# A change to a kernel

A Trainium2 kernel in Tile. Each change is traced through the code before it is run; then its result is given, and at the end why.

## The inputs

From the reference program:

~~~python
D_MODEL = 1024
BATCH = 1
SEQ = 512
DEPTH = 1
DEC_BATCH = 1
DEC_SEQ = 1024
PAST_LEN = 128
HEAD_DIM = 64
HEADS_PER_GROUP = 8
ATTN_PATTERNS = ((128, 1), (512, 4), (2048, 16))
N_GROUPS = len(ATTN_PATTERNS)
N_ATTN_HEADS = N_GROUPS * HEADS_PER_GROUP
ATTN_WIDTH = N_ATTN_HEADS * HEAD_DIM
ATTN_OUT = HEADS_PER_GROUP * HEAD_DIM
SGU_WIDTH = D_MODEL
CHUNK = 128
SGU_GROUPS = 8
SGU_GROUP_DIM = SGU_WIDTH // SGU_GROUPS
D_FF = 4 * D_MODEL
IN_COLS = 3 * ATTN_WIDTH + 2 * SGU_WIDTH + 2 * D_MODEL
EPS = 1e-6
MASK_VALUE = -1e30
kernel_name = "gated_dilated_attn_sgu_encoder"
_drawn_inputs = setup_inputs
def setup_inputs(seed: int = 0) -> dict:
    key = jax.random.key(seed)
    ks = jax.random.split(key, 16)
    f32 = jnp.float32
    def normal(k, shape, scale):
        return jax.random.normal(k, shape, f32) * scale
    return {
        "x_prompt": normal(ks[0], (BATCH, SEQ, D_MODEL), 1.0),
        "x_sample": normal(ks[1], (DEC_BATCH, DEC_SEQ, D_MODEL), 1.0),
        "g_mix": 1.0 + normal(ks[2], (DEPTH, D_MODEL), 0.02),
        "w_in": normal(ks[3], (DEPTH, D_MODEL, IN_COLS), D_MODEL ** -0.5),
        "w_s": normal(ks[4], (DEPTH, SGU_GROUPS, CHUNK, CHUNK), CHUNK ** -0.5),
        "b_s": 1.0 + normal(ks[5], (DEPTH, SGU_GROUPS, CHUNK), 0.02),
        "g_sgu": 1.0 + normal(ks[6], (DEPTH, SGU_WIDTH), 0.02),
        "w_branch_a": normal(ks[7], (DEPTH, ATTN_OUT, D_MODEL), ATTN_OUT ** -0.5),
        "w_branch_b": normal(ks[8], (DEPTH, SGU_WIDTH, D_MODEL), SGU_WIDTH ** -0.5),
        "w_out": normal(ks[9], (DEPTH, D_MODEL, D_MODEL), D_MODEL ** -0.5),
        "g_mlp": 1.0 + normal(ks[10], (DEPTH, D_MODEL), 0.02),
        "w_up": normal(ks[11], (DEPTH, D_MODEL, D_FF), D_MODEL ** -0.5),
        "w_down": normal(ks[12], (DEPTH, D_FF, D_MODEL), D_FF ** -0.5),
        "g_final": 1.0 + normal(ks[13], (D_MODEL,), 0.02),
    }
def setup_inputs(seed=0):
    import zlib
    import numpy as np
    out = dict(_drawn_inputs(seed))
    spreads = {}
    factors = {'g_mix': 4.095, 'b_s': 29.71, 'g_sgu': 29.545, 'g_mlp': 15.338, 'g_final': 7.541}
    for name, (base, spread) in spreads.items():
        noise = np.random.default_rng([zlib.crc32(name.encode()), seed]).standard_normal(out[name].shape)
        drawn = base * np.exp(spread * noise) if base else spread * noise
        out[name] = __import__('jax').numpy.asarray(drawn.astype(out[name].dtype))
    for name, factor in factors.items():
        out[name] = (out[name] * factor).astype(out[name].dtype)
    return out
~~~

## The kernel

This version passes the check below. Parts that the changes do not touch are left out, as marked.

~~~python
from contextlib import ExitStack
import numpy as np
import concourse.bass as bass
import concourse.tile as tile
from concourse import mybir
from concourse._compat import with_exitstack
from concourse.masks import make_identity
F32 = mybir.dt.float32
F32R = mybir.dt.float32r
I32 = mybir.dt.int32
AF = mybir.ActivationFunctionType
ALU = mybir.AluOpType
PSUM = bass.MemoryType.PSUM
DRAM = bass.MemoryType.DRAM
P = 128
DM = 1024
KB = DM // P
NTOK = 1536
NT = NTOK // P
NCH = NTOK // 512
SEQS = ((0, 512), (512, 1024))
NG = 3
HPG = 8
NPAIR = HPG // 2
DIL = (1, 4, 16)
RAD = 64
DFF = 4096
EPS = 1e-6
BIG = 1e30
ROW = 2 * 64 + 4
N_SPLIT, N_RAW = 5, 3
QT = 2
STEPS = 76 / 36
XSTEP = 4
# ... lines 35 to 40 stand in the diff
    band = np.empty((2, P, HPG, 256), np.float32)
    rel = np.abs(np.arange(256)[None] - RAD - np.arange(P)[:, None])
    for g in range(2):
        for h in range(HPG):
            d = slopes[g, h] * (DIL[g] * rel).astype(np.float32)
            band[g, :, h] = np.where(rel <= RAD, d, np.float32(BIG))
    blk = np.empty((2, P, HPG, P), np.float32)
    i = np.arange(P)
    for s, ln in enumerate((32, 64)):
        rel = np.abs(i[None] - i[:, None])
        ok = (i[None] // ln == i[:, None] // ln) & (rel <= RAD)
        for h in range(HPG):
            d = slopes[2, h] * (DIL[2] * rel).astype(np.float32)
            blk[s, :, h] = np.where(ok, d, np.float32(BIG))
    return band, blk
class Group:
    def __init__(self, g):
        d = DIL[g]
        self.chunks = []
        self.tiles = []
        at = {}
        def chunk(c0, n):
            if (c0, n) not in at:
                at[c0, n] = len(self.chunks)
                self.chunks.append((c0, n))
            return at[c0, n]
        for base, S in SEQS:
            L = S // d
            if L < P:
                for c0 in range(base, base + S, P):
                    self.tiles.append((c0, c0, P, 0, [(chunk(c0, P), 0, P)]))
                continue
            for s0 in range(base, base + S, L):
                for c0 in range(s0, s0 + L, P):
                    k0, k1 = max(s0, c0 - RAD), min(s0 + L, c0 + P + RAD)
                    if L == P:
                        cuts = [s0, s0 + L]
                    else:
                        cuts = [s0] + list(range(s0 + RAD, s0 + L, P)) + [s0 + L]
                    cs = [
                        (chunk(a, b - a), a - k0, b - a)
                        for a, b in zip(cuts[:-1], cuts[1:])
                        if a >= k0 and b <= k1
                    ]
                    assert sum(n for _, _, n in cs) == k1 - k0
                    self.tiles.append((c0, k0, k1 - k0, k0 - (c0 - RAD), cs))
        assert len(self.tiles) == NT
@with_exitstack
def encoder_kernel(ctx: ExitStack, tc: tile.TileContext, a):
    nc = tc.nc
    groups = [Group(g) for g in range(NG)]
    w_in = a["w_in"][0]
    x_rows = [a["x_prompt"][0][i * P:(i + 1) * P, :] for i in range(4)]
    x_rows += [a["x_sample"][0][i * P:(i + 1) * P, :] for i in range(8)]
    y_rows = [a["y_prompt"][0][i * P:(i + 1) * P, :] for i in range(4)]
# ... lines 96 to 109 stand in the diff
        return pool.tile([P, 512], F32, tag="acc", name="acc", bufs=bufs)
    def tp_tile():
        return ps.tile([P, 512], F32, tag="tp", name="tp", bufs=2)
    def split(hi, lo, src, eng=nc.vector):
        nc.scalar.copy(hi, src)
        eng.tensor_sub(lo, src, hi.bitcast(F32))
    def weight(src, k, pair=None, eng=nc.vector):
        raw = wp.tile([P, 512], F32, tag="raw", name="raw", bufs=N_RAW).rearrange("p (k n) -> p k n", k=k)
        nc.sync.dma_start(out=raw, in_=src.rearrange("(k p) n -> p k n", p=P))
        if pair is None:
            pair = (wp.tile([P, 512], F32R, tag=s, name=s, bufs=N_SPLIT) for s in ("hi", "lo"))
        hi, lo = (t.rearrange("p (k n) -> p k n", k=k) for t in pair)
        split(hi, lo, raw, eng)
        return hi, lo
    def stationary(src, col, nk):
        return [weight(src[i * 512:(i + 1) * 512, col:col + P], 4) for i in range(nk // 4)]
    def product(out, terms):
        for _ in product_steps(out, terms):
            pass
    def product_steps(out, terms):
        n = len(terms)
        for i, ((sh, sl), (mh, ml)) in enumerate(terms):
            nc.tensor.matmul(out, sh, mh, start=i == 0, stop=False)
            nc.tensor.matmul(out, sh, ml, start=False, stop=False)
            nc.tensor.matmul(out, sl, mh, start=False, stop=i == n - 1)
            yield
    def feature_terms(w, act):
        return [
            (tuple(x[:, k, :] for x in wi), tuple(x[:, k, :] for x in ai))
            for wi, ai in zip(w, act) for k in range(4)
        ]
    def token_terms(act, t, w):
        c = (t % 4) * P
        return [
            (tuple(x[:, k % 4, c:c + P] for x in act[k // 4]), w(k)) for k in range(KB)
        ]
    def resident():
        return [
            tuple(res.tile([P, 4, 512], F32R, tag="res", name=f"res_{s}") for s in "hl")
            for _ in range(2)
        ]
    def rstd_of(parts):
        v = small.tile([P, 1], F32, tag="rs_v", name="rs_v")
        u = small.tile([P, 1], F32, tag="rs_u", name="rs_u")
        iy = small.tile([P, 1], I32, tag="rs_y", name="rs_y")
        nc.vector.scalar_tensor_tensor(
            out=v, in0=parts[:, 0:1], scalar=0.5 * EPS, in1=parts[:, 1:2], op0=ALU.add, op1=ALU.add)
        nc.vector.tensor_scalar(iy, v.bitcast(I32), 1, None, op0=ALU.logical_shift_right)
        nc.vector.tensor_scalar(iy, iy, -1.0, float(0x5F3759DF - 0x400000 - 2 ** 31), op0=ALU.mult, op1=ALU.add)
        y = iy.bitcast(F32)
        for _ in range(3):
            nc.vector.scalar_tensor_tensor(out=u, in0=y, scalar=y, in1=v, op0=ALU.mult, op1=ALU.mult)
            nc.vector.scalar_tensor_tensor(out=y, in0=u, scalar=-1.5, in1=y, op0=ALU.add, op1=ALU.mult)
        return y
    def row_parts(name="parts"):
        return small.tile([P, 2], F32, tag="parts", name=name, bufs=4)
    def square_sum(out, src, pool):
        junk = pool.tile([P, 512], F32, tag="junk", name="junk", bufs=1)
        nc.scalar.activation(junk, src, AF.Square, scale=HALF_MEAN, accum_out=out)
    def normed(out, src, rstd, g):
        nc.vector.scalar_tensor_tensor(out=out, in0=src, scalar=rstd, in1=g, op0=ALU.mult, op1=ALU.mult)
    def load_g(t, src):
        nc.gpsimd.dma_start(out=t, in_=src.partition_broadcast(P))
    def to_features(src, act, t):
        col = (t % 4) * P
        for b0, (hi, lo) in enumerate(act):
            pt = tp_tile()
            for b in range(4):
# ... lines 178 to 184 stand in the diff
        vpool = ph.enter_context(tc.tile_pool(name="vs", bufs=1))
        g_mix, g_sgu = (vpool.tile([P, DM], F32, name=n) for n in ("g_mix", "g_sgu"))
        load_g(g_mix, a["g_mix"][0])
        vs = vpool.tile([P, NT, DM], F32, name="vs")
        vparts = vpool.tile([P, NT, 2], F32, name="vparts")
        def load_x(t):
            raw = vpool.tile([P, 1024], F32, tag="x", name="x", bufs=2)
            parts = row_parts()
            for i in range(2):
                cols = slice(i * 512, (i + 1) * 512)
                eng = (nc.scalar, nc.sync)[i] if t == 0 else nc.gpsimd
                eng.dma_start(out=raw[:, cols], in_=x_rows[t][:, cols])
                if t == 0 and i:
                    junk = vpool.tile([P, 512], F32, tag="junk", name="junk", bufs=1)
                    nc.vector.tensor_tensor_reduce(
                        out=junk, in0=raw[:, cols], in1=raw[:, cols], scale=0.5 / DM, scalar=0.0,
                        op0=ALU.mult, op1=ALU.add, accum_out=parts[:, i:i + 1])
                else:
                    square_sum(parts[:, i:i + 1], raw[:, cols], vpool)
            rstd = rstd_of(parts)
            for i in range(2):
                cols = slice(i * 512, (i + 1) * 512)
                normed(raw[:, cols], raw[:, cols], rstd, g_mix[:, cols])
            return raw
        def x_features(t, raw):
            to_features(raw, hT[t // 4], t)
        with ExitStack() as ph_w:
            more = ph_w.enter_context(tc.tile_pool(name="w_vs", bufs=1))
            def extra(k):
                if k % 2:
                    return [more.tile([P, 512], F32R, tag=s, name=f"vs_{s}", bufs=4) for s in ("hi", "lo")]
            x_features(0, load_x(0))
            load_g(g_sgu, a["g_sgu"][0])
            for ch in range(2):
                cols = slice(ch * 512, (ch + 1) * 512)
                w = [
                    weight(w_in[k * P:(k + 1) * P, C_VS + ch * 512:C_VS + (ch + 1) * 512], 1, extra(k),
                           nc.vector if ch or k >= KP else nc.gpsimd)
                    for k in range(KB)
                ]
                for t in range(NT):
                    more_x = ch == 0 and t + 1 < NT
                    if more_x:
                        raw = load_x(t + 1)
                    acc = acc_tile()
                    steps = product_steps(acc, token_terms(hT[t // 4], t, lambda k: tuple(x[:, 0, :] for x in w[k])))
# ... lines 231 to 236 left out
                    v = vs[:, t, cols]
                    nc.scalar.activation(v, acc, AF.Gelu)
                    square_sum(vparts[:, t, ch:ch + 1], v, vpool)
                    if ch:
                        normed(vs[:, t, :], vs[:, t, :], rstd_of(vparts[:, t, :]), g_sgu)
        up = ph.enter_context(tc.tile_pool(name="u", bufs=1))
        def mix_tokens(g, n, u, wsT, bs):
            mix = tp_tile()
# ... lines 245 to 248 left out
            nc.vector.tensor_add(
                t3, mix.rearrange("p (c t) -> p c t", c=4), bs[:, None, :].to_broadcast([P, 4, P]))
# ... lines 251 to 254 left out
        for g in range(KB):
            ws = up.tile([P, P], F32, tag="ws", name="ws")
            nc.sync.dma_start(out=ws, in_=a["w_s"][0][g])
            bs = up.tile([P, P], F32, tag="bs", name="bs", bufs=2)
            nc.sync.dma_start(out=bs, in_=a["b_s"][0][g].partition_broadcast(P))
            pt = tp_tile()
            nc.tensor.transpose(pt[:, :P], ws, ident)
            wsT = up.tile([P, P], F32, tag="wsT", name="wsT", bufs=2)
            nc.vector.tensor_copy(wsT, pt[:, :P])
            w = stationary(w_in, C_U + g * P, KB)
            for n in range(NCH):
                acc = acc_tile()
                product(acc, feature_terms(w, hT[n]))
                u = up.tile([P, 512], F32, tag="u", name="u", bufs=3)
                nc.scalar.activation(u, acc, AF.Gelu)
                todo.append((g, n, u, wsT, bs))
                if len(todo) > 1:
                    mix_tokens(*todo.pop(0))
        mix_tokens(*todo.pop())
    with ExitStack() as ph:
        ap = ph.enter_context(tc.tile_pool(name="att", bufs=2))
        ps_att = ph.enter_context(tc.tile_pool(name="ps_att", bufs=1, space=PSUM))
        def ordered(g, dst, acc, n, first=0):
# ... lines 278 to 282 left out
            o = dst[:, base - first:base - first + S].rearrange("p (r l) -> p l r", l=L)[:, l0:l0 + 512 // d, :]
            return o, acc.rearrange("p (l r) -> p l r", r=d)
        def head_rows(h):
            return slice(h * 64, (h + 1) * 64)
        def project(w, evacuate, chunks, between=()):
            for n in chunks:
                acc = acc_tile()
                yield from product_steps(acc, feature_terms(w, hT[n]))
                yield from between
                between = ()
                evacuate(acc, n)
        def pair_steps(pairs):
            late = ()
            for g, p, found in pairs:
                c = (g * HPG + 2 * p) * 64
                found["table"] = load_table(g, p)
                kS = ap.tile([P, 2, NTOK], F32R, tag="kS", name="kS")
                qT = ap.tile([P, NTOK], F32, tag="qT", name="qT")
                v = ap.tile([P, 16, P], F32, tag="v", name="v")
                def evacuate_keys(acc, n):
                    for h in range(2):
                        o, i = ordered(g, kS[:, h, :], acc, n)
                        own, other = head_rows(h), head_rows(1 - h)
                        nc.scalar.copy(o[own], i[own])
                        nc.vector.tensor_sub(o[other], i[own], o[own].bitcast(F32))
                wk = stationary(w_in, C_K + c, KB)
                wq = stationary(w_in, C_Q + c, KB)
                yield from project(wk, evacuate_keys, range(NCH), late)
                wv = stationary(w_in, C_V + c, KB)
                yield from project(
                    wq, lambda acc, n: nc.scalar.mul(*ordered(g, qT, acc, n), -0.125), range(NCH))
                found.update(kS=kS, qT=qT, v=v)
                late = ()
                for base, S in SEQS:
                    vT = ap.tile([P, 1024], F32, tag="vT", name="vT", bufs=1)
                    yield from project(
                        wv, lambda acc, n: nc.scalar.copy(*ordered(g, vT, acc, n, base)),
# ... lines 320 to 322 left out
        def load_table(g, p):
            hs = slice(2 * p, 2 * p + 2)
# ... lines 325 to 333 left out
        def values(g, vT, v, base, S):
            chunks = groups[g].chunks
            for want in (P, RAD):
                ids = [i for i, (_, n) in enumerate(chunks) if n == want and base <= chunks[i][0] < base + S]
                for j in range(0, len(ids), 4):
                    part = ids[j:j + 4]
                    pt = tp_tile()
                    for q, i in enumerate(part):
                        c0, n = chunks[i]
                        nc.tensor.transpose(pt[:n, q * P:(q + 1) * P], vT[:, c0 - base:c0 - base + n], ident)
                    slot = place[g][part[0]]
                    nc.vector.tensor_copy(
                        v[:want, slot:slot + len(part), :],
                        pt[:want, :len(part) * P].rearrange("p (c f) -> p c f", f=P))
                    yield
        place = []
# ... lines 350 to 370 stand in the diff
            else:
                seq, rr = scr[512:1536, :].rearrange("(l j r) c -> r l j c", j=8, r=2), 2
# ... lines 373 to 379 stand in the diff
                self.g, self.p, self.ti, self.found = g, p, ti, found
                self.c0, self.k0, self.kn, self.off, self.cs = groups[g].tiles[ti]
            def split_queries(self):
                if self.ti % QT:
                    return
                tiles = groups[self.g].tiles
                assert all(tiles[self.ti + i][0] == self.c0 + i * P for i in range(QT))
                q2 = ap.tile([P, 2, 2, QT * P], F32R, tag="q2", name="q2")
                self.found["q2", self.ti] = q2
                for h in range(2):
                    own, other = head_rows(h), head_rows(1 - h)
                    src = self.found["qT"][own, self.c0:self.c0 + QT * P]
                    nc.scalar.copy(q2[own, h, 0, :], src)
                    nc.scalar.copy(q2[other, h, 0, :], src)
                    for rows in (own, other):
                        nc.vector.tensor_sub(q2[rows, h, 1, :], src, q2[own, h, 0, :].bitcast(F32))
            def scores(self):
                j, kn, found = self.ti % 4, self.kn, self.found
                if j == 0:
                    found["stg", self.ti // 4] = ap.tile([P, 4, ROW], F32, tag="stg", name="stg")
                stg = found["stg", self.ti // 4]
                q2, qi = found["q2", self.ti - self.ti % QT], self.ti % QT
                ss = []
                for h in range(2):
                    s = ps_att.tile([P, 512], F32, tag="s", name="s", bufs=2)
                    for part in range(2):
                        nc.tensor.matmul(
                            s[:, :kn], q2[:, h, part, qi * P:(qi + 1) * P],
                            found["kS"][:, h, self.k0:self.k0 + kn], start=part == 0, stop=part == 1)
                    ss.append(s)
                self.pr = pr = ap.tile([P, 2, 256], F32, tag="pr", name="pr", bufs=3)
                for h in range(2):
                    if self.g < 2:
                        tab = found["table"][:, h, self.off:self.off + kn]
                    else:
                        tab = found["table"][:, 0 if self.ti < 4 else 1, h, :]
                    low = stg[:, j, 128 + h:129 + h]
# ... lines 417 to 423 stand in the diff
                pt = tp_tile()
                self.pT = ap.tile([P, 512], F32, tag="pT", name="pT", bufs=2)
                self.at = {}
                q = 0
                for want in (P, RAD):
                    q0 = q
                    for ci, (_, r0, n) in enumerate(self.cs):
                        if n != want:
                            continue
                        for h in range(2):
                            nc.tensor.transpose(pt[:n, q * P:(q + 1) * P], self.pr[:, h, r0:r0 + n], ident)
                            self.at[ci, h] = q
                            q += 1
                    if q > q0:
                        nc.vector.tensor_copy(self.pT[:want, q0 * P:q * P], pt[:want, q0 * P:q * P])
            def outputs(self):
                j, found = self.ti % 4, self.found
                if j == 0:
                    found["o"] = ps_att.tile([P, 512], F32, tag="o", name="o", bufs=1)
                o = found["o"]
                for h in range(2):
                    for ci, (cid, _, n) in enumerate(self.cs):
                        q = self.at[ci, h]
                        nc.tensor.matmul(
                            o[:, (2 * j + h) * 64:(2 * j + h + 1) * 64], self.pT[:n, q * P:(q + 1) * P],
                            found["v"][:n, place[self.g][cid], h * 64:(h + 1) * 64],
                            start=ci == 0, stop=ci == len(self.cs) - 1)
                if j == 3:
# ... lines 452 to 457 stand in the diff
        AHEAD = {"split_queries": 3, "scores": 2, "outputs": 0, "transposes": 1}
        todo = 0
        for step in range(-3, len(units)):
            while step + 3 < len(units) and "qT" not in units[step + 3].found:
                next(work)
            for stage, ahead in AHEAD.items():
# ... lines 464 to 477 stand in the diff
        fp = ph.enter_context(tc.tile_pool(name="gates", bufs=20))
        rp = ph.enter_context(tc.tile_pool(name="rows", bufs=1))
        def half_tile(name):
            return fp.tile([P, 512], F32, tag="half", name=name)
        def merge_attention(t):
            r = rp.tile([P, NG, NPAIR, ROW], F32, tag="rows", name="rows")
            for g in range(NG):
                nc.sync.dma_start(out=r[:, g], in_=o_scr[g][t * P:(t + 1) * P])
            low = r[:, :, :, 128:130]
            den = r[:, :, :, 130:132]
            m = small.tile([P, NPAIR, 2], F32, tag="m", name="m")
            nc.vector.tensor_tensor(out=m, in0=low[:, 0], in1=low[:, 1], op=ALU.min)
# ... lines 490 to 504 left out
            for g in range(NG):
                dst = (tmp if g else att).rearrange("p (q h c) -> p q h c", q=NPAIR, h=2)
                nc.vector.tensor_mul(
                    dst, r[:, g, :, 0:128].rearrange("p q (h c) -> p q h c", h=2),
                    e[:, g, :, :, None].to_broadcast([P, NPAIR, 2, 64]))
# ... lines 510 to 512 left out
        for n in range(NCH):
            sig = {}
            attT = tuple(resident2(f"att_{s}") for s in "hl")
            for i in range(2 * KB):
                s, m = divmod(i, KB)
                if i % 3 == 0 and i < 12:
                    att = merge_attention(4 * n + i // 3)
                w = stationary(w_in, (C_GB, C_GA)[s] + m * P, KB)
                acc = acc_tile()
                product(acc, feature_terms(w, hT[n]))
                sig[s, m] = half_tile("sig")
                nc.scalar.activation(sig[s, m], acc, AF.Sigmoid)
                if i % 3 == 2 and i < 12:
                    to_features(att, [attT], 4 * n + i // 3)
            sgu = resident()
            for k in range(KB):
# ... lines 529 to 531 left out
                split(hi[:, k % 4, :], lo[:, k % 4, :], raw)
            for m in range(KB):
                w = stationary(a["w_branch_a"][0], m * P, 4)
                acc = acc_tile()
                product(acc, feature_terms(w, [attT]))
                nc.vector.tensor_mul(sig[1, m], acc, sig[1, m])
            for m in range(KB):
                w = stationary(a["w_branch_b"][0], m * P, KB)
                acc = acc_tile()
                product(acc, feature_terms(w, sgu))
                nc.vector.tensor_mul(sig[0, m], acc, sig[0, m])
                nc.vector.tensor_add(sig[0, m], sig[0, m], sig[1, m])
            hT[n] = resident()
# ... lines 545 to 552 stand in the diff
        xt = pp.tile([P, DM], F32, name=f"x1_{t}")
        nc.scalar.dma_start(out=xt, in_=x_rows[t])
# ... lines 555 to 562 stand in the diff
        spare = []
        for k in (range(KB), (6, 7, 0, 1, 2, 3, 4, 5))[ch]:
            pair = None
            if len(w) >= (0, 2)[ch] and len(w) < (6, 8)[ch]:
                if not spare:
                    r = resident2("w_out")
                    spare = [(r[:, 0, :], r[:, 1, :]), (r[:, 2, :], r[:, 3, :])]
                pair = spare.pop(0)
            w[k] = weight(a["w_out"][0][k * P:(k + 1) * P, cols], 1, pair)
        late = None
        for t in range(NT):
            acc = acc_tile()
            terms = token_terms(hT[t // 4], t, lambda k: tuple(x[:, 0, :] for x in w[k]))
            steps = product_steps(acc, [terms[k] for k in w])
            for _ in range(HSTEP):
                next(steps)
            if late:
                h_features(*late)
            for _ in steps:
                pass
# ... lines 583 to 644 stand in the diff
def kernel(**inputs):
    import concourse.bacc as bacc
    from concourse.bass_utils import run_bass_kernel_spmd
    nc = bacc.Bacc("TRN2", target_bir_lowering=False, num_devices=1)
    given = {name: np.ascontiguousarray(inputs[name]) for name in _INS}
    given["band"], given["blk"] = bias_tables()
    arrays, aps = {}, {}
    for name, v in given.items():
        arrays[f"in_{name}_dram"] = v
        aps[name] = nc.dram_tensor(f"in_{name}_dram", v.shape, mybir.dt.from_np(v.dtype), kind="ExternalInput").ap()
    for name, shape in _OUTS:
        aps[name] = nc.dram_tensor(f"out_{name}_dram", shape, F32, kind="ExternalOutput").ap()
# ... lines 657 to 659 left out
    return tuple(r.results[0][f"out_{name}_dram"] for name, _ in _OUTS)
~~~

## The check

Each version is built for the chip and then run in the instruction-level simulator with its race detector on. The run must end, and the outputs must be finite and agree with the reference within bounds. A version can fail by a data race, a semaphore race, a deadlock, NaN or inf, wrong values, a read of memory that it has not written, or a refusal by the build. The simulator fills memory that was never written with NaN and refuses most reads of bytes that still belong to an earlier tile. Tile gives a tile its slot at its first write; tiles of one tag take their slots in the order in which the code first writes them, while other ready work may be reordered; a deadlock over slots is found when the kernel is built.

## Change 1, to the kernel above

~~~diff
--- before.py
+++ after.py
@@ -35,6 +35,11 @@
 KP = 4
 HSTEP = 8
 HALF_MEAN = (0.5 / DM) ** 0.5
+SUMS = ("q5", "q7", "q6", "q4")
+FORMS = ("p1", "p2", "q3", "q4", "q5", "q6", "q7")
+GT = NTOK // 2
+HT = GT // 2
+SUM_ROWS = 8
 C_Q, C_K, C_V, C_U, C_VS, C_GA, C_GB = 0, 1536, 3072, 4608, 5632, 6656, 7680
 def bias_tables():
     slopes = (2.0 ** (-8.0 * np.arange(1, 25) / 24)).astype(np.float32).reshape(NG, HPG)
@@ -96,14 +101,19 @@
     y_rows += [a["y_sample"][0][i * P:(i + 1) * P, :] for i in range(8)]
     const = ctx.enter_context(tc.tile_pool(name="const", bufs=1))
     dram = ctx.enter_context(tc.tile_pool(name="dram", bufs=1, space=DRAM))
-    ps = ctx.enter_context(tc.tile_pool(name="ps", bufs=1, space=PSUM))
+    early = ctx.enter_context(ExitStack())
+    ps = early.enter_context(tc.tile_pool(name="ps", bufs=1, space=PSUM))
     small = ctx.enter_context(tc.tile_pool(name="small", bufs=4))
-    res = ctx.enter_context(tc.tile_pool(name="res", bufs=12))
     wp = ctx.enter_context(tc.tile_pool(name="w", bufs=1))
+    res = early.enter_context(tc.tile_pool(name="res", bufs=12, side="right"))
     ident = const.tile([P, P], F32, name="ident")
     make_identity(nc, ident)
     o_scr = [dram.tile([NTOK, NPAIR, ROW], F32, name=f"o_scr{g}") for g in range(NG)]
     sgu_scr = [dram.tile([P, NTOK], F32, name=f"sgu_scr{k}") for k in range(KB)]
+    h2_scr = dram.tile([KB, P, NTOK], F32, name="h2_scr")
+    x1_scr = dram.tile([NTOK, DM], F32, name="x1_scr")
+    up_sums = {k: dram.tile([DM // 2, DFF // 2], F32, name=f"up_{k}") for k in SUMS}
+    down_sums = {k: dram.tile([DFF // 2, DM // 2], F32, name=f"down_{k}") for k in SUMS}
     acc_from = []
     def acc_tile():
         pool, bufs = acc_from[-1]
@@ -178,7 +188,7 @@
                 nc.tensor.transpose(pt[:, b * P:(b + 1) * P], src[:, (4 * b0 + b) * P:(4 * b0 + b + 1) * P], ident)
             v = pt.rearrange("p (b t) -> p b t", b=4)
             split(hi[:, :, col:col + P], lo[:, :, col:col + P], v)
-    ph1 = ctx.enter_context(ExitStack())
+    ph1 = early.enter_context(ExitStack())
     acc_from.append((ph1.enter_context(tc.tile_pool(name="ps1", bufs=1, space=PSUM)), 3))
     hT = [resident() for n in range(NCH)]
     with ExitStack() as ph:
@@ -350,21 +360,24 @@
         for g in range(NG):
             order = sorted(range(len(groups[g].chunks)), key=lambda i: (-groups[g].chunks[i][1], i))
             place.append({i: s for s, i in enumerate(order)})
+        last_of = {}
+        def put(dst, src):
+            last_of["pool"] = nc.gpsimd.dma_start(out=dst, in_=src)
         def store_rows(g, p, quad, stg):
             scr = o_scr[g][:, p, :]
             d = DIL[g]
             if g == 0:
                 dst = scr[quad * 512:(quad + 1) * 512, :].rearrange("(j t) c -> t j c", j=4)
-                nc.gpsimd.dma_start(out=dst, in_=stg)
+                put(dst, stg)
                 return
             if g == 1:
                 if quad == 0:
                     dst = scr[0:512, :].rearrange("(l r) c -> l r c", r=4)
-                    nc.gpsimd.dma_start(out=dst, in_=stg)
+                    put(dst, stg)
                 else:
                     seq = scr[512:1536, :].rearrange("(h l r) c -> r l h c", r=4, h=2)
                     for i in range(2):
-                        nc.gpsimd.dma_start(out=seq[2 * (quad - 1) + i], in_=stg[:, 2 * i:2 * i + 2, :])
+                        put(seq[2 * (quad - 1) + i], stg[:, 2 * i:2 * i + 2, :])
                 return
             if quad == 0:
                 seq, rr = scr[0:512, :].rearrange("(l j r) c -> r l j c", j=4, r=4), 4
@@ -373,7 +386,7 @@
                 seq = seq[:, :, 4 * (quad - 1):4 * quad, :]
             ln = P // rr
             for r in range(rr):
-                nc.gpsimd.dma_start(out=seq[r], in_=stg[r * ln:(r + 1) * ln, :, :])
+                put(seq[r], stg[r * ln:(r + 1) * ln, :, :])
         class Unit:
             quad_tiles = {}
             def __init__(self, g, p, ti, found):
@@ -417,7 +430,7 @@
                     nc.vector.tensor_tensor_reduce(
                         out=pr[:, h, :kn], in0=ss[h][:, :kn], in1=tab, scale=1.0, scalar=3e38,
                         op0=ALU.add, op1=ALU.min, accum_out=low)
-                    nc.scalar.activation(
+                    last_of["act"] = nc.scalar.activation(
                         pr[:, h, :kn], pr[:, h, :kn], AF.Exp, bias=low, scale=-1.0,
                         accum_out=stg[:, j, 130 + h:131 + h])
             def transposes(self):
@@ -452,6 +465,32 @@
                     stg = found["stg", self.ti // 4]
                     nc.vector.tensor_copy(stg[:, :, 0:128], o.rearrange("p (j c) -> p j c", j=4))
                     store_rows(self.g, self.p, self.ti // 4, stg)
+        def block_sums(w, sums, rows, cols, r0, n):
+            b = {(i, j): w[i * rows + r0:i * rows + r0 + n, j * cols:(j + 1) * cols]
+                 for i in range(2) for j in range(2)}
+            t = {k: sums[k][r0:r0 + n, :] for k in SUMS}
+            def copy(k, src):
+                return lambda: nc.scalar.dma_start(out=t[k], in_=src)
+            def add(k, src):
+                return lambda: nc.gpsimd.dma_start(out=t[k], in_=src, accum_op=ALU.add)
+            return [
+                copy("q5", b[0, 0]), copy("q7", b[0, 1]),
+                add("q5", b[0, 1]), add("q7", b[1, 1]),
+                copy("q6", t["q5"]), add("q6", b[1, 1]),
+                copy("q4", t["q6"]), add("q4", b[1, 0]),
+            ]
+        streams = []
+        for c in range(SUM_ROWS):
+            n = DM // 2 // SUM_ROWS
+            streams.append(block_sums(a["w_up"][0], up_sums, DM // 2, DFF // 2, c * n, n))
+            n = DFF // 2 // SUM_ROWS
+            streams.append(block_sums(a["w_down"][0], down_sums, DFF // 2, DM // 2, c * n, n))
+        transfers = [s[i] for q in range(0, len(streams), 4) for i in range(8) for s in streams[q:q + 4]]
+        def next_transfer():
+            if not transfers or len(last_of) < 2:
+                return
+            with tc.issue_after(last_of["act"].ins), tc.issue_after(last_of["pool"].ins):
+                transfers.pop(0)()
         pairs = [(g, p, {}) for g in range(NG) for p in range(NPAIR)]
         units = [Unit(g, p, ti, found) for g, p, found in pairs for ti in range(NT)]
         work = pair_steps(pairs)
@@ -464,14 +503,16 @@
                 u = step + ahead
                 if 0 <= u < len(units):
                     getattr(units[u], stage)()
+                if stage == "outputs":
+                    next_transfer()
                 if stage != "split_queries":
                     todo += STEPS
                     while todo >= 1:
                         next(work, None)
                         todo -= 1
     ph1.close()
-    acc_from.append((ctx.enter_context(tc.tile_pool(name="ps2", bufs=1, space=PSUM)), 6))
-    res2 = ctx.enter_context(tc.tile_pool(name="res2", bufs=3))
+    acc_from.append((early.enter_context(tc.tile_pool(name="ps2", bufs=1, space=PSUM)), 6))
+    res2 = early.enter_context(tc.tile_pool(name="res2", bufs=3, side="right"))
     def resident2(name):
         return res2.tile([P, 4, 512], F32R, tag="res2", name=name)
     with ExitStack() as ph:
@@ -545,8 +586,8 @@
             for m in range(KB):
                 hi, lo = hT[n][m // 4]
                 split(hi[:, m % 4, :], lo[:, m % 4, :], sig[0, m])
-    pp = ctx.enter_context(tc.tile_pool(name="post", bufs=1))
-    g_mlp, g_final = (pp.tile([P, DM], F32, tag="g", name=n) for n in ("g_mlp", "g_final"))
+    pp = early.enter_context(tc.tile_pool(name="post", bufs=1))
+    g_mlp = pp.tile([P, DM], F32, name="g_mlp")
     load_g(g_mlp, a["g_mlp"][0])
     x1, x_parts = [], []
     for t in range(NT):
@@ -555,8 +596,15 @@
         x1.append(xt)
         x_parts.append(pp.tile([P, 2], F32, name=f"xp_{t}"))
     def h_features(t, halves):
-        for h, act in zip(halves, hT[t // 4]):
-            to_features(h, [act], t)
+        for i, h in enumerate(halves):
+            pt = tp_tile()
+            for b in range(4):
+                nc.tensor.transpose(pt[:, b * P:(b + 1) * P], h[:, b * P:(b + 1) * P], ident)
+            hT2 = pp.tile([P, 512], F32, tag="half", name="h2T", bufs=2)
+            nc.scalar.copy(hT2, pt)
+            nc.sync.dma_start(
+                out=h2_scr[4 * i:4 * i + 4, :, t * P:(t + 1) * P].rearrange("k p t -> p k t"),
+                in_=hT2.rearrange("p (k t) -> p k t", k=4))
     for ch in range(2):
         cols = slice(ch * 512, (ch + 1) * 512)
         w = {}
@@ -583,62 +631,177 @@
             nc.vector.tensor_add(x1[t][:, cols], x1[t][:, cols], acc)
             square_sum(x_parts[t][:, ch:ch + 1], x1[t][:, cols], pp)
             if ch:
+                nc.sync.dma_start(out=x1_scr[t * P:(t + 1) * P, :], in_=x1[t])
                 rstd = rstd_of(x_parts[t])
                 hs = []
                 for i in range(2):
                     cs = slice(i * 512, (i + 1) * 512)
-                    h = pp.tile([P, 512], F32, tag="half", name="h2", bufs=2)
+                    h = pp.tile([P, 512], F32, tag="h2", name="h2", bufs=4)
                     normed(h, x1[t][:, cs], rstd, g_mlp[:, cs])
                     hs.append(h)
                 late = t, hs
         if late:
             h_features(*late)
-    NF = 2
-    for fc in range(0, DFF // P, NF):
-        last = fc + NF == DFF // P
-        act = [resident2("act") for n in range(NCH)]
-        order = [(f, n) for f in range(NF) for n in range(NCH)]
-        if fc == 0:
-            load_g(g_final, a["g_final"])
-            order.sort(key=lambda fn: fn[1])
-        w = {}
-        for f, n in order:
-            if f not in w:
-                w[f] = stationary(a["w_up"][0], (fc + f) * P, KB)
-            acc = acc_tile()
-            product(acc, feature_terms(w[f], hT[n]))
-            r = pp.tile([P, 512], F32, tag="half", name="relu2", bufs=2)
-            nc.scalar.activation(r, acc, AF.Relu)
-            nc.vector.tensor_mul(r, r, r)
-            split(act[n][:, 2 * f, :], act[n][:, 2 * f + 1, :], r)
-        wd = {}
-        for ch in range(2):
-            for f in range(NF):
-                wd[f, ch] = weight(a["w_down"][0][(fc + f) * P:(fc + f + 1) * P, ch * 512:(ch + 1) * 512], 1)
-        order = [(t, ch) for ch in range(2) for t in range(NT)]
-        if last:
-            order.sort()
-        for t, ch in order:
-            cols = slice(ch * 512, (ch + 1) * 512)
-            c = (t % 4) * P
-            acc = acc_tile()
-            product(acc, [
-                (tuple(act[t // 4][:, 2 * f + i, c:c + P] for i in range(2)), tuple(x[:, 0, :] for x in wd[f, ch]))
-                for f in range(NF)
-            ])
-            nc.vector.tensor_add(x1[t][:, cols], x1[t][:, cols], acc)
-            if last:
-                square_sum(x_parts[t][:, ch:ch + 1], x1[t][:, cols], pp)
-                if ch:
-                    rstd = rstd_of(x_parts[t])
-                    for i in range(2):
-                        cols = slice(i * 512, (i + 1) * 512)
-                        if t < NT - 1:
-                            nc.scalar.mul(x1[t][:, cols], x1[t][:, cols], rstd)
-                            nc.gpsimd.tensor_mul(x1[t][:, cols], x1[t][:, cols], g_final[:, cols])
-                        else:
-                            normed(x1[t][:, cols], x1[t][:, cols], rstd, g_final[:, cols])
-                        (nc.scalar if t == NT - 1 and i else nc.sync).dma_start(out=y_rows[t][:, cols], in_=x1[t][:, cols])
+    early.close()
+    mp = ctx.enter_context(tc.tile_pool(name="mlp", bufs=1, reuse_waits="tile"))
+    slabs = ctx.enter_context(tc.tile_pool(name="slabs", bufs=6, side="right", reuse_waits="tile"))
+    ps3 = ctx.enter_context(tc.tile_pool(name="ps3", bufs=8, space=PSUM, reuse_waits="tile"))
+    g_final = mp.tile([P, DM], F32, name="g_final")
+    load_g(g_final, a["g_final"])
+    def unit(name):
+        return mp.tile([P, HT], F32, tag="unit", name=name, bufs=13)
+    def bank():
+        return ps3.tile([P, 512], F32, tag="acc", name="acc")
+    class Forms:
+        def __init__(self, name):
+            self.slab = slabs.tile([P, 2, 7, HT], F32R, tag="slab", name=name)
+        def put(self, form, src):
+            i = FORMS.index(form)
+            split(self.slab[:, 0, i, :], self.slab[:, 1, i, :], src)
+        def sums(self, a11, a21, a22):
+            s1, s2, s3 = unit("s1"), unit("s2"), unit("s3")
+            nc.vector.tensor_sub(s3, a11, a21)
+            nc.vector.tensor_sub(s1, a21, a22)
+            nc.vector.tensor_add(s2, s3, a22)
+            self.put("q7", s3)
+            self.put("q5", s1)
+            self.put("q6", s2)
+            return s2
+        def last(self, a12, s2):
+            s4 = unit("s4")
+            self.put("p2", a12)
+            nc.vector.tensor_sub(s4, a12, s2)
+            self.put("q3", s4)
+        def of(self, form):
+            i = FORMS.index(form)
+            return self.slab[:, 0, i, :], self.slab[:, 1, i, :]
+    def block_of(w, sums, form, rows, cols, r, c):
+        if form in SUMS:
+            return sums[form][r, c]
+        i, j = {"p1": (0, 0), "p2": (1, 0), "q3": (1, 1)}[form]
+        return w[i * rows + r.start:i * rows + r.stop, j * cols + c.start:j * cols + c.stop]
+    def up_products(hf, j, forms):
+        c = slice(j * P, (j + 1) * P)
+        held = {}
+        def squared(x, src):
+            nc.scalar.activation(x, src, AF.Relu)
+            nc.scalar.activation(x, x, AF.Square)
+        for form in ("p1", "q6", "p2", "q7", "q5", "q4", "q3"):
+            w = weight(block_of(a["w_up"][0], up_sums, form, DM // 2, DFF // 2, slice(0, DM // 2), c), 4)
+            on = {"p2": "p1", "q3": "q5"}.get(form)
+            acc = held[on] if on else bank()
+            held[form] = acc
+            acc = acc[:, :HT]
+            for k in range(4):
+                sh, sl = (x[:, k, :] for x in w)
+                mh, ml = hf[k].of(form)
+                for n, (st, mv) in enumerate(((sh, mh), (sh, ml), (sl, mh))):
+                    nc.tensor.matmul(
+                        acc, st, mv, start=not on and k == 0 and n == 0, stop=k == 3 and n == 2,
+                        skip_group_check=bool(on))
+            if form == "p1":
+                p1 = unit("p1")
+                nc.scalar.copy(p1, acc)
+            elif form == "q6":
+                v = unit("v")
+                nc.vector.tensor_sub(v, acc, p1)
+            elif form == "p2":
+                a11 = unit("a11")
+                squared(a11, acc)
+                forms.put("p1", a11)
+            elif form == "q7":
+                z = unit("z")
+                nc.vector.tensor_sub(z, v, acc)
+            elif form == "q5":
+                a22 = unit("a22")
+                nc.vector.tensor_add(a22, z, acc)
+                squared(a22, a22)
+                forms.put("q4", a22)
+            elif form == "q4":
+                a21 = unit("a21")
+                nc.vector.tensor_sub(a21, acc, z)
+                squared(a21, a21)
+                s2 = forms.sums(a11, a21, a22)
+            elif form == "q3":
+                a12 = unit("a12")
+                nc.vector.tensor_add(a12, v, acc)
+                squared(a12, a12)
+                forms.last(a12, s2)
+    def down_products(act, c, x):
+        held = {}
+        for form in ("p1", "q4", "q6", "q7", "q5", "p2", "q3"):
+            w = [
+                weight(block_of(a["w_down"][0], down_sums, form, DFF // 2, DM // 2,
+                                slice((2 * c + k) * P, (2 * c + k + 1) * P), slice(0, 512)), 1)
+                for k in range(2)
+            ]
+            on = {"p2": "p1", "q3": "q5"}.get(form)
+            for t in range(3):
+                acc = held[on, t] if on else bank()
+                held[form, t] = acc
+                for k in range(2):
+                    sh, sl = (y[:, t * P:(t + 1) * P] for y in act[k].of(form))
+                    mh, ml = (y[:, 0, :] for y in w[k])
+                    for n, (st, mv) in enumerate(((sh, mh), (sh, ml), (sl, mh))):
+                        nc.tensor.matmul(
+                            acc, st, mv, start=not on and k == 0 and n == 0, stop=k == 1 and n == 2,
+                            skip_group_check=bool(on))
+                x11, x12 = (x[t][:, i * 512:(i + 1) * 512] for i in range(2))
+                x21, x22 = (x[3 + t][:, i * 512:(i + 1) * 512] for i in range(2))
+                if form == "p1":
+                    held["p", t] = mp.tile([P, 512], F32, tag="p", name="p", bufs=3)
+                    nc.scalar.copy(held["p", t], acc)
+                elif form == "q4":
+                    nc.vector.tensor_add(x21, x21, acc)
+                elif form == "q6":
+                    v = held["p", t]
+                    nc.vector.tensor_sub(v, acc, v)
+                elif form == "q7":
+                    z = mp.tile([P, 512], F32, tag="z", name="z", bufs=2)
+                    nc.vector.tensor_sub(z, held["p", t], acc)
+                    nc.gpsimd.tensor_sub(x21, x21, z)
+                    nc.gpsimd.tensor_add(x22, x22, z)
+                elif form == "q5":
+                    nc.vector.tensor_add(x22, x22, acc)
+                elif form == "p2":
+                    nc.vector.tensor_add(x11, x11, acc)
+                elif form == "q3":
+                    nc.vector.tensor_add(x12, x12, acc)
+                    nc.gpsimd.tensor_add(x12, x12, held["p", t])
+    for g in range(2):
+        hf = []
+        for k in range(4):
+            parts = {}
+            for s, r in ((0, 0), (0, 1), (1, 1), (1, 0)):
+                parts[r, s] = unit(f"h{r}{s}")
+                c0 = g * GT + r * HT
+                nc.sync.dma_start(out=parts[r, s], in_=h2_scr[4 * s + k, :, c0:c0 + HT])
+            f = Forms("hf")
+            f.put("p1", parts[0, 0])
+            s2 = f.sums(parts[0, 0], parts[1, 0], parts[1, 1])
+            f.put("q4", parts[1, 1])
+            f.last(parts[0, 1], s2)
+            hf.append(f)
+        x = []
+        for t in range(6):
+            x.append(mp.tile([P, DM], F32, tag="x", name="x", bufs=6))
+            t0 = (6 * g + t) * P
+            nc.sync.dma_start(out=x[t], in_=x1_scr[t0:t0 + P, :])
+        for c in range(DFF // P // 4):
+            act = []
+            for j in range(2):
+                act.append(Forms("act"))
+                up_products(hf, 2 * c + j, act[j])
+            down_products(act, c, x)
+        for t in range(6):
+            parts = row_parts()
+            for i in range(2):
+                square_sum(parts[:, i:i + 1], x[t][:, i * 512:(i + 1) * 512], mp)
+            rstd = rstd_of(parts)
+            for i in range(2):
+                cols = slice(i * 512, (i + 1) * 512)
+                normed(x[t][:, cols], x[t][:, cols], rstd, g_final[:, cols])
+                (nc.scalar, nc.sync)[i].dma_start(out=y_rows[6 * g + t][:, cols], in_=x[t][:, cols])
 _INS = ["x_prompt", "x_sample", "g_mix", "w_in", "w_s", "b_s", "g_sgu", "w_branch_a", "w_branch_b", "w_out",
         "g_mlp", "w_up", "w_down", "g_final"]
 _OUTS = [("y_prompt", (1, 512, 1024)), ("y_sample", (1, 1024, 1024))]
~~~

### Trace

1. The diff in order.
- Constants: `SUMS`, `FORMS`, `GT`=768, `HT`=384, `SUM_ROWS`=8.
- Pools: `ps` and `res` move into `early`, `res` with `side="right"`. New DRAM tiles are `h2_scr`, `x1_scr`, `up_sums` and `down_sums`.
- Attention: `put` and `last_of` record instructions. `block_sums` issues DRAM copies and accumulating DMAs, one per outputs stage.
- `ps2`, `res2` and `post` move into `early`. `g_mlp` is a tile of its own.
- `h_features` writes `h2_scr` through tag `half`. `h2` gets its own tag with 4 buffers.
- The old MLP goes. Pools `mlp`, `slabs` and `ps3` come, with `Forms`, `up_products`, `down_products` and a final norm.

2. Are the weight sums complete before use? There are 16 streams of 8 transfers, 128 in all. `last_of` has both keys once the first quad is stored, at unit 3. Calls then run from step 3 to step 143, 141 of them, so all 128 are issued. With n=64 rows (up) or 256 rows (down), c=0 covers 0:64 and c=7 covers 448:512, or 1792:2048. Every row is written.

3. Order within one stream: `copy("q5", b[0, 0])`, `add("q5", b[0, 1])`, `copy("q6", t["q5"])`, `add("q6", b[1, 1])`, `copy("q4", t["q6"])`, `add("q4", b[1, 0])`. The Trainium skill's DMA page says that one DMA reading another's output needs a completion wait, and that an accumulating DMA must not overlap another access. All these are tile accesses, so Tile derives the RAW and WAW waits. `issue_after` only adds edges. Accumulation is issued from gpsimd, the engine the page requires. This closes by tracked dependencies.

4. Do the seven products give the right blocks? Let A be tokens and B weights. Weight sums: q5=B11+B12, q7=B12+B22, q6=B11+B12+B22, q4=q6+B21. Activation sums: q7=A11-A21, q5=A21-A22, q6=A11-A21+A22, q3=A12-q6, q4=A22. With v=q6-p1, v+q5+q3 = A11B12+A12B22. With z=v-q7 = -A21B11+A22(B11+B12+B22), z+q5 = A21B12+A22B22 and q4-z = A21B11+A22B21. p1+p2 is C11. All four are exact. `block_of` gives p2=(1,0) and q3=(1,1), which match.

5. Accumulation on a held bank: p2 uses `start=not on`, false, on p1's bank after p1 was read. The engine read changes no `has_written` bits, and no other group starts in that bank, so p2 adds. q3 adds to q5 the same way. `squared(a22, a22)` works on the SBUF copy, leaving q5 intact for q3. Correct.

6. Down indices: `x11 += acc` at p2 adds p1+p2; `x21 += q4`, then `x21 -= z`; `x22 += z` and q5; x12 gets q5+q3 plus v in `held["p", t]`. For t=0, x[0] and x[3] are tokens 0 and 384 of the group, matching `c0 = g * GT + r * HT`. Rows `(2 * c + k) * P` end at 2048 for c=7, k=1. GpSimd only touches SBUF, and each vector subtraction has at most one PSUM input.

7. PSUM slots: `tp` 2 and `ps2` 6 fill 8 banks, and `early.close()` frees them before `ps3` takes 8. In down, the three p1 banks and three q5 banks stay live, leaving two for others; slots come from a free pool, so no cycle appears. Slabs: 4 `hf` and 2 `act`, six in all, each released after the code-earlier down pass. Units: 11 per up call against 13 slots, with earlier ones released on the way.

8. SBUF in the final phase, in bytes per partition. Slab: 2*7*384*4=21504, six make 129024. Units: 13*1536=19968. x: 6*4096=24576. `g_final` 4096, `p` 6144, `z` 4096, `junk` 2048. `mlp` is 60928. The open `w` pool is (5+5+3)*2048=26624. Sum 216576, plus `ident` 512 and `small`, at least 4 tags of 4 padded 32-byte slots, 512: 217600.

9. What is the limit? The Trainium skill's SBUF page gives 224 KiB active less 16 KiB of DMA scratch, about 208 KiB = 212992. `Bacc(...)` is printed with no scratch option. The final phase is then over by 4608.

10. The post phase, in which `res`, `res2` and `w` are all still open: `res` 12*8192=98304, `res2` 24576, `w` 26624, sum 149504. `post`: `g_mlp` 4096, x1 12*4096=49152, `xp` 384, `junk` 2048, `half` 4096 and new `h2` 4*2048=8192, sum 67968. With `ident` and `small` it is 218496, over by 5504. Placing `res` on the right does not enlarge the memory.

11. Does the same count agree with the old code? Without the 8192 of `h2`, old post is 210304, under 212992. The first phase is 98304+26624+8192+49152+96→128+8192+2048+16384+512+512=210048, also under. The printed attention tiles, with `res` and `w`, reach 204928 before the table and constants. So the old phases fit the 208 KiB bound with 2 to 3 KiB spare, and the count contradicts no passing constant.

12. Remaining: `h2_scr` is written for every t, both halves, before `early.close()`, with `late` flushed at the end. `x1_scr` is written in the `ch` branch after both column halves are added. Both are tracked DRAM tiles, read later by sync DMAs.

13. Weighing: algebra, coverage, banks and DRAM order close. Two phases sum above the stated usable SBUF, on every schedule and already at allocation. The doubt is whether the builder's bound is exactly 212992, since the page calls it approximate. The expected result is a refusal for lack of space, met first in pool `post`.

Verdict before the run: the build refuses it (chance of passing: 42 in 100).

### Result

The version was refused by the build.

~~~text
ValueError: Not enough space for pool "post" with 66.375 kb per partition, max_allocated=0 in MemoryType.SB. There was 59.84375 kb per partition left
  Pool allocated at kernel.py:589
  line 821, in kernel: encoder_kernel(tc, aps)
~~~

## Trying a fix

Step 10 found this fault. Pool `post` asks for 66.375 kb, its counted 67968 bytes, against 59.84375 kb, or 61280: short by 6688. Step 8's final phase also overflows: closing `res` and `res2` leaves 184160 bytes for `mlp` and `slabs`, which need 189952, short by 5792.

~~~diff
--- before.py
+++ after.py
@@ -601,5 +601,5 @@
             for b in range(4):
                 nc.tensor.transpose(pt[:, b * P:(b + 1) * P], h[:, b * P:(b + 1) * P], ident)
-            hT2 = pp.tile([P, 512], F32, tag="half", name="h2T", bufs=2)
+            hT2 = wp.tile([P, 512], F32, tag="raw", name="h2T", bufs=N_RAW)
             nc.scalar.copy(hT2, pt)
             nc.sync.dma_start(
@@ -637,5 +637,5 @@
                 for i in range(2):
                     cs = slice(i * 512, (i + 1) * 512)
-                    h = pp.tile([P, 512], F32, tag="h2", name="h2", bufs=4)
+                    h = pp.tile([P, 512], F32, tag="h2", name="h2", bufs=2)
                     normed(h, x1[t][:, cs], rstd, g_mlp[:, cs])
                     hs.append(h)
@@ -650,5 +650,5 @@
     load_g(g_final, a["g_final"])
     def unit(name):
-        return mp.tile([P, HT], F32, tag="unit", name=name, bufs=13)
+        return mp.tile([P, HT], F32, tag="unit", name=name, bufs=9)
     def bank():
         return ps3.tile([P, 512], F32, tag="acc", name="acc")
~~~

`post` drops to 59776 bytes, 1504 under its room. Tag `raw` already exists, and its `w_out` weight tiles end before the first `h2T`. Two `h2` slots suffice because `h_features` reads the old pair before the next is written. Nine `unit` slots cover at most seven live tiles and bring `mlp` plus `slabs` to 183808, 352 under. The main risk is a fault in the new phase that the refusal hid. Chance of passing: 77 in 100.

The patched version passed the check.

The run confirms that both phases now fit; the patched version was not run on a chip. The patch cures the fault for the check. It gives up two of the four `h2` slots, the two slots that `h2T` had to itself (it now shares `raw` with the weight staging) and four of the 13 `unit` slots. No run tested a hunk alone, so the need for the `unit` cut rests on the count.

## Why change 1 failed

The rule, that pools open at once must fit the partition together, comes from the message. Before the change `h2` shared tag `half`, and `g_mlp` and `g_final` shared one 4096-byte slot, so `post` took 59776 bytes beside the same open pools. The separate `h2` tag adds 8192. `early.close()`, which frees `res` and `res2`, comes only after the loop, and `w` belongs to `ctx`.

On a chip. The build refuses this version, so no program exists and nothing reaches a chip.

The trace in hindsight. The forecast was right; step 10 decided it, and its 67968 for `post` is exact. "over by 5504" is false: 6688. If the bound is 212992, the missing 1184 bytes lie outside `post`, likely in `small`, where `m` was not counted and part of `merge_attention` is left out.

Step 8's "217600" is low by about the same amount, so by the count the final phase is short 5792, not step 9's "over by 4608"; the refused build did not report that phase. The patched version trims it too.

Step 11: "96→128" is false, as 96 is already a multiple of 32; "2 to 3 KiB spare" is false for old `post`, which had 1504 bytes. If the 1184 bytes lie in `const` and `small`, which are open in both phases, it is false for the first phase too, which had 1792.

Step 7: "each released after the code-earlier down pass" is false for the four `hf` slabs, read through c=7.

The doubt in step 13 is settled for the outcome only: the message prints what is left, not the bound itself.

To carry over. When a change gives a tile its own tag or more buffers in a pool opened beside large pools still open, add that phase up in bytes, and count every small tag when the margin is below a few KiB.
